# A change to a kernel

A Trainium2 kernel in Tile. Each change is traced through the code before it is run; then its result is given, and at the end why.

## The inputs

From the reference program:

~~~python
D_MODEL = 2048
BATCH = 1
SEQ = 256
DEPTH = 2
MEM_LEN = 256
HEAD_DIM = 128
MIX_W = D_MODEL
MEM_HEADS = 4
MEM_W = MEM_HEADS * HEAD_DIM
POOL_W = MIX_W - MEM_W
POOL_WINDOWS = (2, 4, 8, 16)
POOL_GROUPS = len(POOL_WINDOWS)
POOL_GC = POOL_W // POOL_GROUPS
NSA_W = MIX_W - MEM_W
NSA_HEADS = NSA_W // HEAD_DIM
NSA_KV_HEADS = 4
NSA_GROUP = NSA_HEADS // NSA_KV_HEADS
NSA_KV_W = NSA_KV_HEADS * HEAD_DIM
CMP_LEN = 32
CMP_STRIDE = 16
CMP_HID = 256
SEL_LEN = 64
SEL_TOPK = 16
WINDOW = 512
Q_CHUNK = 32
ROT_DIM = HEAD_DIM // 4
ROPE_THETA = 500000.0
NORM_EPS = 1e-6
FORCE_SCORE = 1e4
NEG_INF = -1e30
kernel_name = "yoco_pool_nsa_memory_hybrid"
_drawn_inputs = setup_inputs
def setup_inputs(seed: int = 0) -> dict:
    key = jax.random.key(seed)
    ks = jax.random.split(key, 20)
    n_a = DEPTH // 2
    n_b = DEPTH - n_a
    f32 = jnp.float32
    def w(k, shape, fan_in):
        return jax.random.normal(k, shape, f32) * (fan_in ** -0.5)
    def gain(k, shape):
        return 1.0 + 0.05 * jax.random.normal(k, shape, f32)
    x = jax.random.normal(ks[0], (BATCH, SEQ, D_MODEL), f32)
    mem = jax.random.normal(ks[1], (BATCH, MEM_LEN, D_MODEL), f32)
    offs = jax.random.randint(ks[2], (BATCH, 1), 0, 1024, dtype=jnp.int32)
    positions = (offs + jnp.arange(SEQ, dtype=jnp.int32)[None, :]).astype(jnp.int32)
    b_in_w = 2 * NSA_W + 3 * NSA_HEADS + 2 * MEM_W
    return {
        "x": x,
        "mem": mem,
        "positions": positions,
        "norm_g": gain(ks[3], (DEPTH, D_MODEL)),
        "mem_norm_g": gain(ks[4], (DEPTH, D_MODEL)),
        "w_mem_kv": w(ks[5], (DEPTH, D_MODEL, 2 * MEM_W), D_MODEL),
        "w_out": w(ks[6], (DEPTH, MIX_W, D_MODEL), MIX_W),
        "a_w_in": w(ks[7], (n_a, D_MODEL, 2 * POOL_W + 2 * MEM_W), D_MODEL),
        "a_w_pool": w(ks[8], (n_a, POOL_GROUPS, POOL_GC, POOL_GC), POOL_GC),
        "a_pool_scale": gain(ks[9], (n_a, POOL_W)),
        "b_w_in": w(ks[10], (n_b, D_MODEL, b_in_w), D_MODEL),
        "kv_norm_g": gain(ks[11], (D_MODEL,)),
        "w_kv": w(ks[12], (D_MODEL, 6 * NSA_KV_W), D_MODEL),
        "cmp_pe": 0.1 * jax.random.normal(ks[13], (2, CMP_LEN, HEAD_DIM), f32),
        "cmp_w1": w(ks[14], (2, CMP_LEN * HEAD_DIM, CMP_HID), CMP_LEN * HEAD_DIM),
        "cmp_w2": w(ks[15], (2, CMP_HID, HEAD_DIM), CMP_HID),
        "final_g": gain(ks[16], (D_MODEL,)),
    }
def setup_inputs(seed=0):
    import zlib
    import numpy as np
    out = dict(_drawn_inputs(seed))
    spreads = {}
    factors = {'mem_norm_g': 8.0, 'kv_norm_g': 8.0, 'cmp_pe': 4.576}
    for name, (base, spread) in spreads.items():
        noise = np.random.default_rng([zlib.crc32(name.encode()), seed]).standard_normal(out[name].shape)
        drawn = base * np.exp(spread * noise) if base else spread * noise
        out[name] = __import__('jax').numpy.asarray(drawn.astype(out[name].dtype))
    for name, factor in factors.items():
        out[name] = (out[name] * factor).astype(out[name].dtype)
    return out
~~~

## The kernel

This version passes the check below. Parts that the changes do not touch are left out, as marked.

~~~python
import math
from collections import deque
import numpy as np
import concourse.bass as bass
import concourse.tile as tile
from concourse import mybir
from concourse._compat import with_exitstack
F32 = mybir.dt.float32
F32R = mybir.dt.float32r
BF16 = mybir.dt.bfloat16
I32 = mybir.dt.int32
AF = mybir.ActivationFunctionType
ALU = mybir.AluOpType
AX = mybir.AxisListType
PSUM = bass.MemoryType.PSUM
DRAM = bass.MemoryType.DRAM
P = 128
S = 256
D = 2048
KT = D // P
HD = 128
SCALE = HD ** -0.5
EPS = 1e-6
NEG = -2.0 ** 100
POOL_WINDOWS = (2, 4, 8, 16)
NCMP = 15
MAGIC = 12582912.0
C_ID = 0
C_BT = C_ID + 128
BT_W = 144 + 128
C_M1 = C_BT + 4 * BT_W
C_MC = C_M1 + 256
C_RV = C_MC + 32
C_INV = C_RV + 2
C_N = C_INV + 16
def const_array():
    c = np.zeros((P, C_N), np.float32)
    c[:, C_ID:C_ID + 128] = np.eye(P, dtype=np.float32)
    t = np.arange(S)
    for gi, win in enumerate(POOL_WINDOWS):
        s_ = np.arange(S)[:, None]
        b = ((s_ <= t) & (s_ > t - win)) / np.minimum(t + 1, win) - (s_ == t)
        o = C_BT + gi * BT_W
        c[:, o:o + 144] = b[:128, :144]
        c[:, o + 144:o + BT_W] = b[128:, 128:]
    p = np.arange(P)[:, None]
    c[:, C_M1:C_M1 + 256] = np.where(np.arange(256)[None, :] <= p + 128, 0.0, NEG)
    n = np.arange(16)[None, :]
    for a in range(2):
        ok = (n < NCMP) & (16 * n + 31 <= p + 128 * a)
        c[:, C_MC + 16 * a:C_MC + 16 * a + 16] = np.where(ok, 0.0, NEG)
        c[:, C_RV + a] = (p[:, 0] + 128 * a) >= 31
    c[:, C_INV:C_INV + 16] = (500000.0 ** (-np.arange(16, dtype=np.float64) * 2.0 / 32)).astype(np.float32)[None, :]
    return c
@with_exitstack
def tile_trunk(ctx, tc, x, mem, positions, norm_g, mem_norm_g, w_mem_kv, w_out, a_w_in, a_w_pool,
               a_pool_scale, b_w_in, kv_norm_g, w_kv, cmp_pe, cmp_w1, cmp_w2, final_g, consts, out):
    nc = tc.nc
    V, A, G, T = nc.vector, nc.scalar, nc.gpsimd, nc.tensor
    def pool(name, bufs, **kw):
        return ctx.enter_context(tc.tile_pool(name=name, bufs=bufs, **kw))
    cp = pool("cp", 1)
    big = pool("big", 2)
    wr = pool("wr", 4)
    wsp = pool("wsp", 3)
    kvp = pool("kvp", 1)
    wk = pool("wk", 2)
    sm = pool("sm", 4)
    pj = pool("pj", 4, space=PSUM)
# ... lines 70 to 72 left out
    def f32(ap):
        return ap.bitcast(F32)
    bg = deque()
    def pump():
        moved, i = False, 0
        while i < len(bg):
            gen, beside = bg[i]
            if i and not beside:
                break
            try:
                next(gen)
                moved, i = True, i + 1
            except StopIteration:
                del bg[i]
        return moved
    def flush(upto=None):
        while bg and (upto is None or any(g is upto for g, _ in bg)):
            pump()
    def later(gen, beside=False):
        bg.append((gen, beside))
        return gen
    def natural():
        return wk.tile([P, 2, 512], F32, name="nat", tag="nat", bufs=3)
    def pst(name):
        return ms.tile([P, 512], F32, name=name, tag="ms")
    def qpair():
        return [wk.tile([P, S], F32R, name=f"q{i}", tag="q", bufs=8) for i in range(2)]
    def split_scaled(hi, lo, src, scale):
        A.activation(hi, src, AF.Copy, scale=scale)
        V.scalar_tensor_tensor(lo, src, scale, f32(hi), op0=ALU.mult, op1=ALU.subtract)
    def split(hi, lo, src, eng=None):
        A.copy(hi, src)
        (eng or V).tensor_tensor(out=lo, in0=src, in1=f32(hi), op=ALU.subtract)
    def mm3(o, s, m, start, stop, **kw):
        T.matmul(o, s[0], m[1], start=start, stop=False, **kw)
        T.matmul(o, s[0], m[0], start=False, stop=False, **kw)
        T.matmul(o, s[1], m[0], start=False, stop=stop, **kw)
    def wload(src, gain=None, dst=None):
        a, n = src.shape[1], src.shape[2]
        raw = wr.tile([P, 1024], F32, name="raw")[:, 0:a * n].rearrange("p (a n) -> p a n", n=n)
        nc.sync.dma_start(raw, src)
        wh, wl = dst or [wsp.tile([P, 1024], F32R, name=z)[:, 0:a * n].rearrange("p (a n) -> p a n", n=n)
# ... lines 115 to 121 left out
    def project(w, c0, nw, xs, gain=None, groups=None, pp=None, done=True, pre=None):
        wv = w.rearrange("(kt p) n -> p kt n", p=P)
        fresh = pp is None
        if fresh:
            pp = [pj.tile([P, 512], F32, name=f"pp{s}", tag="pp")[:, 0:nw] for s in range(2)]
        groups = list(range(KT // 2)) if groups is None else groups
        for i, kg in enumerate(groups):
            if pre:
                pre(kg)
            wt = wload(wv[:, 2 * kg:2 * kg + 2, c0:c0 + nw], gain[:, 2 * kg:2 * kg + 2] if gain is not None else None)
            for a in range(2):
                k = 2 * kg + a
                first = fresh and i == 0 and a == 0
                last = done and i == len(groups) - 1 and a == 1
                for s in range(2):
                    r = slice(s * P, (s + 1) * P)
                    mm3(pp[s], [z[:, r] for z in xs[k]], [z[:, a, :] for z in wt], first, last)
            pump()
        return pp
    def rstd_of(ss, name):
        n = ss.shape[1]
        v = cp.tile([P, n], F32, name=name + "_v")
        V.reduce_sum(v, ss, axis=AX.X)
        V.tensor_scalar(v, v, 1.0 / D, EPS, op0=ALU.mult, op1=ALU.add)
        r = cp.tile([P, n], F32, name=name)
        G.tensor_tensor(out=r, in0=v, in1=mhalf.to_broadcast([P, n]), op=ALU.pow)
        return r
    def big_pair(name):
        h = big.tile([P, KT, S], F32R, name=name + "h", tag="bigh")
        l = big.tile([P, KT, S], F32R, name=name + "l", tag="bigl")
        return [(h[:, k, :], l[:, k, :]) for k in range(KT)]
    def square_sum(src, acc):
        jk = wk.tile([P, 512], BF16, name="sqj", tag="sqj", bufs=1)[:, 0:src.shape[1]]
        A.activation(jk, src, AF.Square, accum_out=acc)
    def two_T(nat, k0, dst, gain=None):
        ps = pst("psT").rearrange("p (a s) -> p a s", s=S)
        n = len(dst)
        for a in range(n):
            for t in range(2):
                T.transpose(ps[:, a, t * P:(t + 1) * P], nat[:, t, (k0 + a) * P:(k0 + a + 1) * P], ident)
        for a in range(n):
            if gain is None:
                split(*dst[a], ps[:, a, :])
            else:
                split_scaled(*dst[a], ps[:, a, :], gain[:, a:a + 1])
    def rows_scaled(pp, r, nw):
        nat = natural()
        for t in range(2):
            A.activation(nat[:, t, 0:nw], pp[t][:, 0:nw], AF.Copy, scale=r[:, t:t + 1])
        return nat
    def silu_gate(pp, r, nw):
        gn = natural()
        for t in range(2):
            A.activation(gn[:, t, 0:nw], pp[t], AF.Silu, scale=r[:, t:t + 1])
        return gn
    def values(pp, r, vv):
        for t in range(2):
            split_scaled(vv[0][:, t, :], vv[1][:, t, :], pp[t], r[:, t:t + 1])
    def keys_T(nat, hi, lo):
        for h0 in (0, 2):
            ps = pst("psH").rearrange("p (a s) -> p a s", s=S)
            for a in range(2):
                for t in range(2):
                    T.transpose(ps[:, a, t * P:(t + 1) * P], nat[:, t, (h0 + a) * P:(h0 + a + 1) * P], ident)
            split(hi[:, h0:h0 + 2, :], lo[:, h0:h0 + 2, :], ps)
            yield
    def q_T(nat, h):
        ps = pst("psQ")[:, 0:S]
        for t in range(2):
            T.transpose(ps[:, t * P:(t + 1) * P], nat[:, t, h * P:(h + 1) * P], ident)
        q = qpair()
        split(q[0], q[1], ps)
        return q
    def gate_T(gn, h):
        ps = pst("psG")[:, 0:S]
        for t in range(2):
            T.transpose(ps[:, t * P:(t + 1) * P], gn[:, t, h * P:(h + 1) * P], ident)
        gt = wk.tile([P, S], F32, name="gt", tag="gt", bufs=5)
        A.copy(gt, ps)
        return gt
    def gated_out(o, gt, yh, yl):
        y = wk.tile([P, S], F32, name="yf", tag="yf", bufs=2)
        V.tensor_tensor(out=y, in0=o, in1=gt, op=ALU.mult)
        split(yh, yl, y, G)
    def mem_attention(qn, gn, kT, vv, ys):
        qs, gt = [], []
        for h in range(4):
            qs.append(q_T(qn, h))
            if h % 2:
                yield
        pms = {}
        def scores(h):
            sc = pst("scm").rearrange("p (t m) -> p t m", m=S)
            for t in range(2):
                r = slice(t * P, (t + 1) * P)
                mm3(sc[:, t, :], [z[:, r] for z in qs[h]], [z[:, h, :] for z in kT], True, True)
            mx = sm.tile([P, 2], F32, name="mmx")
            V.reduce_max(mx, sc, axis=AX.X)
            V.tensor_scalar(mx, mx, -SCALE, None, op0=ALU.mult)
            pm = wk.tile([P, 800], F32, name="pm", tag="pm", bufs=2)[:, 0:512].rearrange("p (t m) -> p t m", m=S)
            su = sm.tile([P, 2], F32, name="msu")
            for t in range(2):
                A.activation(pm[:, t, :], sc[:, t, :], AF.Exp, bias=mx[:, t:t + 1], scale=SCALE,
                             accum_out=su[:, t:t + 1])
            V.reciprocal(su, su)
            for t in range(2):
                V.tensor_scalar(pm[:, t, :], pm[:, t, :], su[:, t:t + 1], None, op0=ALU.mult)
            pms[h] = pm
        def transposed(h):
            ps = pst("ptm").rearrange("p (a s) -> p a s", s=S)
            for m in range(2):
                for t in range(2):
                    T.transpose(ps[:, m, t * P:(t + 1) * P], pms[h][:, t, m * P:(m + 1) * P], ident)
            pt = [wk.tile([P, 2, S], F32R, name=f"pA{i}", tag=f"pA{i}") for i in range(2)]
            split(*pt, ps)
            pms[h] = pt
        def outs(h):
            o = ot.tile([P, 512], F32, name="o_m", tag="ot")[:, 0:S]
            for m in range(2):
                mm3(o, [z[:, m, h * HD:(h + 1) * HD] for z in vv], [z[:, m, :] for z in pms[h]], m == 0, m == 1)
            gated_out(o, gt[h], *ys[h])
        scores(0)
        gt.append(gate_T(gn, 0))
        yield
        scores(1)
        gt.append(gate_T(gn, 1))
        yield
        gt.append(gate_T(gn, 2))
        gt.append(gate_T(gn, 3))
        yield
        for h in range(4):
            transposed(h)
            yield
            outs(h)
            if h + 2 < 4:
                scores(h + 2)
            yield
    cst = cp.tile([P, C_N], F32, name="cst")
    ident = cst[:, C_ID:C_ID + 128]
    nc.scalar.dma_start(ident, consts[:, C_ID:C_ID + 128])
    rows = wk.tile([92, 128], F32, name="rows", tag="pm", bufs=2)
    nc.scalar.dma_start(rows[0:32, :], mem_norm_g.rearrange("l (k p) -> (l k) p", p=P))
    nc.scalar.dma_start(rows[32:64, :], norm_g.rearrange("l (k p) -> (l k) p", p=P))
    nc.scalar.dma_start(rows[64:80, :], kv_norm_g.rearrange("(k p) -> k p", p=P))
    nc.scalar.dma_start(rows[80:92, :], a_pool_scale.rearrange("o (k p) -> (o k) p", p=P))
    perow = wk.tile([64, 128], F32, name="perow", tag="pm", bufs=2)
    nc.scalar.dma_start(perow, cmp_pe.rearrange("a l d -> (a l) d"))
    mask1 = cst[:, C_M1:C_M1 + 256]
    mask0 = cst[:, C_M1 + 128:C_M1 + 256]
    invf = cst[:, C_INV:C_INV + 16]
    mhalf = cp.tile([P, 1], F32, name="mhalf")
    G.memset(mhalf, -0.5)
    posi = cp.tile([P, 3], I32, name="posi")
    G.memset(posi, 0)
    wz = wk.tile([P, 512], BF16, name="wz", tag="sqj", bufs=1)
    V.memset(wz, 0.0)
    wo = ot.tile([P, 512], F32, name="wo", tag="ot")
    for i in range(7):
        T.matmul(wo, wz[:, 0:128], wz, start=i == 0, stop=i == 6)
    cols = cp.tile([P, 160], F32, name="cols")
    tp = pst("tp_cols")
    T.transpose(tp[:, 0:92], rows, ident[:92, :92])
    T.transpose(tp[:, 92:156], perow, ident[:64, :64])
    V.tensor_copy(cols[:, 0:156], tp[:, 0:156])
    memg = [cols[:, 0:16], cols[:, 16:32]]
    ng = [cols[:, 32:48], cols[:, 48:64]]
    kvg = cols[:, 64:80]
    psc = cols[:, 80:92]
    pecol = [cols[:, 92:124], cols[:, 124:156]]
    trig = cp.tile([P, 3, 2, 32], F32, name="trig")
    def rotary_tables():
        nc.gpsimd.dma_start(cst[:, 128:], consts[:, 128:])
        nc.gpsimd.dma_start(posi[:, 0:2], positions.rearrange("o (t p) -> p (o t)", p=P))
        for g in range(4):
            nc.gpsimd.dma_start(posi[16 * g:16 * g + NCMP, 2:3],
                                positions[0, 31:31 + 16 * NCMP - 15:16].rearrange("(n o) -> n o", o=1))
        yield
        yield
        posf = cp.tile([P, 3], F32, name="posf")
        V.tensor_copy(posf, posi)
        ang = wk.tile([P, 48], F32, name="ang", tag="rp1", bufs=1)
        kk = wk.tile([P, 48], F32, name="kk", tag="rp2", bufs=1)
        for a in range(3):
            V.tensor_scalar(ang[:, 16 * a:16 * a + 16], invf, posf[:, a:a + 1], None, op0=ALU.mult)
        V.tensor_scalar(kk, ang, 1.0 / (2 * math.pi), MAGIC, op0=ALU.mult, op1=ALU.add)
        V.tensor_scalar(kk, kk, -MAGIC, None, op0=ALU.add)
        yield
        rem = 2 * math.pi
        for bits in (5, 14, 22, None):
            piece = rem if bits is None else math.floor(rem * 2 ** bits) / 2 ** bits
            rem -= piece
            V.scalar_tensor_tensor(ang, kk, -piece, ang, op0=ALU.mult, op1=ALU.add)
        V.tensor_scalar(ang, ang, 3.1415925, -3.1415925, op0=ALU.min, op1=ALU.max)
        yield
        angv = ang.rearrange("p (a j) -> p a j", j=16)
        sn = cp.tile([P, 3, 16], F32, name="sn")
        A.activation(sn, angv, AF.Sin)
        hs = cp.tile([P, 3, 16], F32, name="hs")
        A.activation(hs, angv, AF.Sin, scale=0.5)
        V.tensor_tensor(out=hs, in0=hs, in1=hs, op=ALU.mult)
        V.tensor_scalar(trig[:, :, 0, 0:16], hs, -2.0, 1.0, op0=ALU.mult, op1=ALU.add)
        V.tensor_scalar(trig[:, :, 0, 16:32], hs, -2.0, 1.0, op0=ALU.mult, op1=ALU.add)
        V.tensor_scalar(trig[:, :, 1, 0:16], sn, -1.0, None, op0=ALU.mult)
        V.tensor_copy(trig[:, :, 1, 16:32], sn)
        yield
    def rope(v, h, a0, na, np_=P):
        cb = trig[:np_, a0:a0 + na, 0, :].unsqueeze(2).to_broadcast([np_, na, h, 32])
        sl = trig[:np_, a0:a0 + na, 1, 0:16].unsqueeze(2).to_broadcast([np_, na, h, 16])
        sh = trig[:np_, a0:a0 + na, 1, 16:32].unsqueeze(2).to_broadcast([np_, na, h, 16])
        t1 = wk.tile([P, 2, 4, 32], F32, name="rp1", tag="rp1", bufs=1)[:np_, 0:na, 0:h, :]
        t2 = wk.tile([P, 2, 4, 32], F32, name="rp2", tag="rp2", bufs=1)[:np_, 0:na, 0:h, :]
        V.tensor_tensor(out=t1, in0=v[:, :, :, 0:32], in1=cb, op=ALU.mult)
        V.tensor_tensor(out=t2[:, :, :, 0:16], in0=v[:, :, :, 16:32], in1=sl, op=ALU.mult)
        V.tensor_tensor(out=t2[:, :, :, 16:32], in0=v[:, :, :, 0:16], in1=sh, op=ALU.mult)
        V.tensor_tensor(out=v[:, :, :, 0:32], in0=t1, in1=t2, op=ALU.add)
    def heads(nat, n):
        return nat[:, :, 0:n * HD].rearrange("p t (h d) -> p t h d", d=HD)
    memT = big_pair("mt")
    mn = [kvp.tile([P, 2, 2, 512], F32, name=f"mn{i}", tag=("bk", "bv")[i]) for i in range(2)]
    mv = mem[0].rearrange("(t p) d -> p t d", p=P)
    mss = cp.tile([P, 2, 4], F32, name="mss")
    def mem_chunk(c):
        return mn[c // 2][:, c % 2]
    def pre_mem(kg):
        c = kg // 2
        if kg % 2 == 0:
            nc.sync.dma_start(mem_chunk(c), mv[:, :, c * 512:(c + 1) * 512])
        two_T(mem_chunk(c), 2 * (kg % 2), memT[2 * kg:2 * kg + 2])
    def mem_squares():
        yield
        yield
        yield
        for c in range(4):
            for t in range(2):
                square_sum(mem_chunk(c)[:, t, :], mss[:, t, c:c + 1])
            yield
    sq = later(mem_squares())
    kT0 = kvp.tile([P, 2, 4, S], F32R, name="ak", tag="ak")
    v0 = kvp.tile([P, 2, 2, 512], F32R, name="av", tag="av")
    kT0, v0 = [kT0[:, i] for i in range(2)], [v0[:, i] for i in range(2)]
    pp = project(w_mem_kv[0], 0, 512, memT, memg[0], pre=pre_mem)
    flush(sq)
    rm = rstd_of(mss, "rm")
    later(keys_T(rows_scaled(pp, rm, 512), *kT0))
    x0 = big_pair("x0")
    xv = x[0].rearrange("(t p) d -> p t d", p=P)
    xss = cp.tile([P, 2, 4], F32, name="xss")
    def x_transposes():
        for c in range(4):
            xn = natural()
            nc.sync.dma_start(xn, xv[:, :, c * 512:(c + 1) * 512])
            yield
            for j in range(2):
                k = 4 * c + 2 * j
                square_sum(xn[:, j, :], xss[:, j, c:c + 1])
                two_T(xn, 2 * j, x0[k:k + 2], ng[0][:, k:k + 2])
                yield
    later(rotary_tables())
    xt = later(x_transposes())
    pp = project(w_mem_kv[0], 512, 512, memT, memg[0])
    values(pp, rm, v0)
    kT1 = kvp.tile([P, 2, 4, S], F32R, name="bk", tag="bk")
    v1 = kvp.tile([P, 2, 2, 512], F32R, name="bv", tag="bv")
    kT1, v1 = [kT1[:, i] for i in range(2)], [v1[:, i] for i in range(2)]
    pp = project(w_mem_kv[1], 0, 512, memT, memg[1])
    later(keys_T(rows_scaled(pp, rm, 512), *kT1))
    pp = project(w_mem_kv[1], 512, 512, memT, memg[1])
    values(pp, rm, v1)
    flush()
    rx = rstd_of(xss, "rx")
    y0 = big_pair("y0")
    qn = rows_scaled(project(a_w_in[0], 3072, 512, x0), rx, 512)
    gn = silu_gate(project(a_w_in[0], 3584, 512, x0), rx, 512)
    later(mem_attention(qn, gn, kT0, v0, y0[12:]))
    def pooled(g, un, ds_, wps):
        bt = cst[:, C_BT + g * BT_W:C_BT + (g + 1) * BT_W]
        wpv = a_w_pool[0, g].rearrange("(a p) n -> p a n", p=P)
        for c in range(3):
            pool_, tags = (kvp, ("vc0", "vc1")) if c == 2 else (wk, ("pB0", "pB1"))
            dst = [pool_.tile([P, 512], F32R, name=f"wp{i}", tag=tags[i])[:, 0:384]
# ... lines 402 to 432 left out
    h1d = dr.tile([S, D], F32, name="h1d")
    h1v = h1d.rearrange("(t p) d -> p t d", p=P)
    ov = out[0].rearrange("(t p) d -> p t d", p=P)
    h1 = big_pair("h1")
    ss1 = cp.tile([P, 2, 4], F32, name="ss1")
    def h1_T(xr, c):
        yield
        for j in range(2):
            k = 4 * c + 2 * j
            two_T(xr, 2 * j, h1[k:k + 2])
            yield
# ... lines 444 to 458 left out
    bw = b_w_in[0]
    pp = project(bw, 3108, 512, h1, ng[1], groups=[0, 1, 2, 3, 4, 5], done=False)
    flush()
    pp = project(bw, 3108, 512, h1, ng[1], groups=[6, 7], pp=pp)
    r1 = rstd_of(ss1, "r1")
    nr1 = cp.tile([P, 2], F32, name="nr1")
    V.tensor_scalar(nr1, r1, -1.0, None, op0=ALU.mult)
    y1 = big_pair("y1")
    qn = rows_scaled(pp, r1, 512)
    gn = silu_gate(project(bw, 3620, 512, h1, ng[1]), r1, 512)
    later(mem_attention(qn, gn, kT1, v1, y1[12:]))
    kc = [kvp.tile([P, 4, 16], F32R, name=f"kc{i}") for i in range(2)]
    vs = kvp.tile([P, 2, 2, 512], F32R, name="vs", tag="ak")
    vw = kvp.tile([P, 2, 2, 512], F32R, name="vw", tag="av")
    vs, vw = [vs[:, i] for i in range(2)], [vw[:, i] for i in range(2)]
    vc = [kvp.tile([P, 4, HD], F32R, name=f"vc{i}", tag=f"vc{i}") for i in range(2)]
    def compress(idx, nat):
        zs = [kvp.tile([P, 32, 4, 16], F32R, name=f"z{i}", tag=("bk", "bv")[i]) for i in range(2)]
        pe = pecol[idx]
        for g in range(4):
            z = wk.tile([P, 800], F32, name="z", tag="pm", bufs=2)[:, 0:512].rearrange("p (l n) -> p l n", n=16)
            ps = pst("psC")[:, 0:S]
            for t in range(2):
                T.transpose(ps[:, t * P:(t + 1) * P], nat[:, t, g * P:(g + 1) * P], ident)
            G.memset(z[:, 16:32, 15:16], 0.0)
            pv = ps.rearrange("p (n l) -> p l n", l=16)
            V.tensor_tensor(out=z[:, 0:16, :], in0=pv, in1=pe[:, 0:16].unsqueeze(2).to_broadcast([P, 16, 16]), op=ALU.add)
            V.tensor_tensor(out=z[:, 16:32, 0:15], in0=pv[:, :, 1:16],
                            in1=pe[:, 16:32].unsqueeze(2).to_broadcast([P, 16, 15]), op=ALU.add)
            split(zs[0][:, :, g, :], zs[1][:, :, g, :], z)
            yield
        yield
        w1 = cmp_w1[idx].rearrange("(l p) n -> p l n", p=P)
        hp = ot.tile([P, 512], F32, name="hp", tag="ot")[0:64, 0:256]
        for lg in range(8):
            wt = wload(w1[:, 4 * lg:4 * lg + 4, :])
            for a in range(4):
                l = 4 * lg + a
                mm3(hp, [z[:, l, :, :] for z in zs], [z[:, a, :] for z in wt], l == 0, l == 31)
            yield
        hn = wk.tile([64, 256], F32, name="hn", tag="pm", bufs=2)
        A.activation(hn, hp, AF.Silu)
        yield
        ps = pst("hT")[:, 0:128].rearrange("p (a n) -> p a n", n=64)
        for a in range(2):
            T.transpose(ps[:, a, :], hn[:, a * P:(a + 1) * P], ident[:64, :64])
        hh = [wk.tile([P, 2, 64], F32R, name=f"hh{i}", tag=f"hh{i}", bufs=1) for i in range(2)]
        split(*hh, ps)
        w2 = wload(cmp_w2[idx].rearrange("(a p) n -> p a n", p=P))
        yield
        if idx == 0:
            o = ot.tile([P, 512], F32, name="kco", tag="ot")[0:64, 0:128]
            for a in range(2):
                mm3(o, [z[:, a, :] for z in hh], [z[:, a, :] for z in w2], a == 0, a == 1)
            kn = wk.tile([64, 128], F32, name="kn", tag="pm", bufs=2)
            V.tensor_copy(kn, o)
            rope(kn.unsqueeze(1).unsqueeze(1), 1, 2, 1, 64)
            yield
            yield
            ps = pst("kcT")[:, 0:64]
            T.transpose(ps, kn, ident[:64, :64])
            split(*kc, ps.rearrange("p (g n) -> p g n", n=16))
        else:
            o = ot.tile([P, 512], F32, name="vco", tag="ot")[0:16, :].rearrange("p (g d) -> p g d", d=HD)
            for g in range(4):
                n_ = slice(16 * g, 16 * g + 16)
                for a in range(2):
                    mm3(o[:, g, :], [z[:, a, n_] for z in hh], [z[:, a, :] for z in w2], a == 0, a == 1)
            split(vc[0][0:16], vc[1][0:16], o)
        yield
    kcn = rows_scaled(project(w_kv, 0, 512, h1, kvg), r1, 512)
    pp = project(w_kv, 512, 512, h1, kvg)
    flush()
    later(compress(0, kcn))
    vcn = rows_scaled(pp, r1, 512)
    values(project(w_kv, 1536, 512, h1, kvg), r1, vs)
    later(compress(1, vcn))
    values(project(w_kv, 2560, 512, h1, kvg), r1, vw)
    ksn = rows_scaled(project(w_kv, 1024, 512, h1, kvg), r1, 512)
    rope(heads(ksn, 4), 4, 0, 2)
    flush()
    kn = [kvp.tile([P, 4, 512], F32R, name=f"kn{i}", tag=("bk", "bv")[i]) for i in range(2)]
    later(keys_T(ksn, *[z[:, :, 0:256] for z in kn]))
    kwn = rows_scaled(project(w_kv, 2048, 512, h1, kvg), r1, 512)
    rope(heads(kwn, 4), 4, 0, 2)
    later(keys_T(kwn, *[z[:, :, 256:512] for z in kn]))
    gates = cp.tile([P, 2, 36], F32, name="gates")
    def nsa_group(g, qn, gref):
        qs, gt, pms = [], [], {}
        kcg = [z[:, g, :] for z in kc]
        def scores(h):
            q0, q1 = [z[:, 0:P] for z in qs[h]], [z[:, P:S] for z in qs[h]]
            pm = wk.tile([P, 800], F32, name="pm", tag="pm", bufs=2)
            s0 = pst("sc0")
            k0 = [z[:, g, :].rearrange("p (a m) -> p a m", m=256)[:, :, 0:128] for z in kn]
            mm3(s0[:, 0:256].rearrange("p (a m) -> p a m", m=128), q0, k0, True, True)
            mm3(s0[:, 256:272], q0, kcg, True, True)
            mm3(s0[:, 272:288], q1, kcg, True, True)
            s1 = pst("sc1")
            mm3(s1, q1, [z[:, g, :] for z in kn], True, True)
            mx = sm.tile([P, 2, 3], F32, name="nmx")
            su = sm.tile([P, 2, 3], F32, name="nsu")
            segs = [(s0[:, 0:128], 512, 128, mask0, 0, 1), (s0[:, 128:256], 640, 128, mask0, 0, 2),
                    (s0[:, 256:272], 768, 16, cst[:, C_MC:C_MC + 16], 0, 0),
                    (s0[:, 272:288], 784, 16, cst[:, C_MC + 16:C_MC + 32], 1, 0),
                    (s1[:, 0:256], 0, 256, mask1, 1, 1), (s1[:, 256:512], 256, 256, mask1, 1, 2)]
            for src, o, n, mk, t, b in segs:
                V.tensor_tensor_reduce(pm[:, o:o + n], src, mk, 1.0, -3.0e38, ALU.add, ALU.max, mx[:, t, b:b + 1])
            V.tensor_scalar(mx, mx, -SCALE, None, op0=ALU.mult)
            for src, o, n, mk, t, b in segs:
                A.activation(pm[:, o:o + n], pm[:, o:o + n], AF.Exp, bias=mx[:, t, b:b + 1], scale=SCALE,
                             accum_out=su[:, t, b:b + 1])
            cf = sm.tile([P, 2, 3], F32, name="ncf")
            V.reciprocal(cf, su)
            hd = 3 * g + h
            V.tensor_tensor(out=cf, in0=cf, in1=gates[:, :, 3 * hd:3 * hd + 3], op=ALU.mult)
            for src, o, n, mk, t, b in segs:
                V.tensor_scalar(pm[:, o:o + n], pm[:, o:o + n], cf[:, t, b:b + 1], None, op0=ALU.mult)
            pms[h] = pm
        def transposed(h):
            pm = pms[h]
            pa = pst("ptA").rearrange("p (a s) -> p a s", s=S)
            for a in range(2):
                T.transpose(pa[:, a, 0:P], pm[:, 512 + 128 * a:640 + 128 * a], ident)
                T.transpose(pa[:, a, P:S], pm[:, 256 * a:256 * a + 128], ident)
            pA = [wk.tile([P, 2, S], F32R, name=f"pA{i}", tag=f"pA{i}") for i in range(2)]
            split(*pA, pa)
            pb = pst("ptB")
            for a in range(2):
                T.transpose(pb[:, a * P:(a + 1) * P], pm[:, 256 * a + 128:256 * a + 256], ident)
                T.transpose(pb[0:16, 256 + a * P:256 + (a + 1) * P], pm[:, 768 + 16 * a:784 + 16 * a], ident)
            pB = [wk.tile([P, 512], F32R, name=f"pB{i}", tag=f"pB{i}") for i in range(2)]
            split(*[z[:, 0:256] for z in pB], pb[:, 0:256])
            split(*[z[0:16, 256:512] for z in pB], pb[0:16, 256:512])
            pms[h] = pA, pB
        def outs(h):
            pA, pB = pms[h]
            hd = 3 * g + h
            o = ot.tile([P, 512], F32, name="o_n", tag="ot")[:, 0:S]
            d_ = slice(g * HD, (g + 1) * HD)
            kw = dict(skip_group_check=True)
            mm3(o, [z[:, 0, d_] for z in vs], [z[:, 0, :] for z in pA], True, False, **kw)
            mm3(o, [z[:, 0, d_] for z in vw], [z[:, 1, :] for z in pA], False, False, **kw)
            mm3(o[:, P:S], [z[:, 1, d_] for z in vs], [z[:, 0:128] for z in pB], False, False, **kw)
            mm3(o[:, P:S], [z[:, 1, d_] for z in vw], [z[:, 128:256] for z in pB], False, False, **kw)
            mm3(o, [z[0:16, g, :] for z in vc], [z[0:16, 256:512] for z in pB], False, True, **kw)
            gated_out(o, gt[h], *y1[hd])
        def steps(n):
            for _ in range(n):
                yield
        qs += [q_T(qn, 0), q_T(qn, 1)]
        yield
        qs.append(q_T(qn, 2))
        yield
        scores(0)
        yield from steps(4)
        scores(1)
        yield from steps(3)
        while not gref:
            yield
        transposed(0)
        gt.append(gate_T(gref[0], 0))
        yield
        gt += [gate_T(gref[0], 1), gate_T(gref[0], 2)]
        yield
        outs(0)
        scores(2)
        yield from steps(2)
# ... lines 627 to 631 left out
        yield from steps(2)
        outs(2)
        yield
    groups_ = []
    for g in (3, 0, 1, 2):
        pq = project(bw, 384 * g, 420 if g == 3 else 384, h1, ng[1])
        if g == 3:
            for t in range(2):
                A.activation(gates[:, t, :], pq[t][:, 384:420], AF.Exp, scale=nr1[:, t:t + 1])
            V.tensor_scalar(gates, gates, 1.0, None, op0=ALU.add)
            V.reciprocal(gates, gates)
            for t in range(2):
                gc = gates[:, t, :].rearrange("p (h b) -> p h b", b=3)[:, :, 0]
                V.tensor_scalar(gc, gc, cst[:, C_RV + t:C_RV + t + 1], None, op0=ALU.mult)
        qn = rows_scaled(pq, r1, 384)
        rope(heads(qn, 3), 3, 0, 2)
        gref = []
        groups_.append(later(nsa_group(g, qn, gref), True))
        gref.append(silu_gate(project(bw, 1572 + 384 * g, 384, h1, ng[1]), r1, 384))
    fgv = final_g.rearrange("(o n) -> o n", o=1)
    ss2 = cp.tile([P, 2, 8], F32, name="ss2")
    V.memset(ss2, 0.0)
    hg = [kvp.tile([P, D], F32, name=f"hg{t}", tag=("ak", "av")[t]) for t in range(2)]
    early, rest = [6, 7, 5, 0, 1, 2], [4, 3]
    def residual(n_):
        xr = natural()
        nc.sync.dma_start(xr[:, :, 0:n_.stop - n_.start], h1v[:, :, n_])
        fgb = wk.tile([P, 512], F32, name="fgb", tag="pm", bufs=2)[:, 0:n_.stop - n_.start]
        nc.sync.dma_start(fgb, fgv[:, n_].to_broadcast([P, n_.stop - n_.start]))
        return xr, fgb
    def finish(pp_, xr, fgb, n_, t, part):
        w_ = n_.stop - n_.start
        V.tensor_tensor(out=xr[:, t, 0:w_], in0=pp_, in1=xr[:, t, 0:w_], op=ALU.add)
        square_sum(xr[:, t, 0:w_], ss2[:, t, part:part + 1])
        V.tensor_tensor(out=hg[t][:, n_], in0=xr[:, t, 0:w_], in1=fgb, op=ALU.mult)
    def store(t):
        r2 = rstd_of(ss2[:, t:t + 1, :], f"r2_{t}")
        for i, (o, n) in enumerate(((0, 512), (1280, 384), (512, 768), (1664, 384))):
            z = hg[t][:, o:o + n]
            if i % 2:
                A.activation(z, z, AF.Copy, scale=r2)
            else:
                V.tensor_scalar(z, z, r2, None, op0=ALU.mult)
            (nc.scalar if i % 2 else nc.sync).dma_start(ov[:, t, o:o + n], z)
    cn = [slice(512 * c, 512 * c + 512) for c in range(3)] + [slice(1536, 1792), slice(1792, 2048)]
    flush(groups_[2])
    p0 = project(w_out[1], 0, 512, y1, groups=early, done=False)
    p1 = project(w_out[1], 512, 512, y1, groups=early, done=False)
    flush()
    p0 = project(w_out[1], 0, 512, y1, groups=rest, pp=p0)
    z0 = residual(cn[0])
    for t in range(2):
        finish(p0[t], *z0, cn[0], t, 0)
    p1 = project(w_out[1], 512, 512, y1, groups=rest, pp=p1)
    z1 = residual(cn[1])
    for t in range(2):
        finish(p1[t], *z1, cn[1], t, 1)
    lw = [big.tile([P, KT, 256], F32R, name=f"lw{i}", tag=("bigh", "bigl")[i]) for i in range(2)]
    wv = w_out[1].rearrange("(kt p) n -> p kt n", p=P)
    def last_weights():
        for kq in range(4):
            k_ = slice(4 * kq, 4 * kq + 4)
            wload(wv[:, k_, cn[4]], dst=[z[:, k_, :] for z in lw])
            yield
            yield
# ... lines 697 to 707 left out
    for t in range(2):
        p4 = pj.tile([P, 512], F32, name="p4", tag="pp")[:, 0:256]
        r = slice(t * P, (t + 1) * P)
        for k in range(KT):
            mm3(p4, [z[:, r] for z in y1[k]], [z[:, k, :] for z in lw], k == 0, k == KT - 1)
        finish(p4, *z4, cn[4], t, 4)
        store(t)
_INS = ['x', 'mem', 'positions', 'norm_g', 'mem_norm_g', 'w_mem_kv', 'w_out', 'a_w_in', 'a_w_pool',
        'a_pool_scale', 'b_w_in', 'kv_norm_g', 'w_kv', 'cmp_pe', 'cmp_w1', 'cmp_w2', 'final_g']
_OUTS = [((1, 256, 2048), 'float32')]
def kernel(**inputs):
    import concourse.bacc as _bacc
    from concourse.bass_utils import run_bass_kernel_spmd as _run
    nc = _bacc.Bacc("TRN2", target_bir_lowering=False, num_devices=1)
    arrays, args = {}, []
    arrs = [(n, np.ascontiguousarray(inputs[n])) for n in _INS] + [("consts", const_array())]
    for name, a in arrs:
        arrays[f"in_{name}_dram"] = a
        args.append(nc.dram_tensor(f"in_{name}_dram", a.shape, mybir.dt.from_np(a.dtype), kind="ExternalInput").ap())
    for i, (shape, dtype) in enumerate(_OUTS):
        dt = mybir.dt.from_np(np.dtype(dtype))
        args.append(nc.dram_tensor(f"out_{i}_dram", shape, dt, kind="ExternalOutput").ap())
    with tile.TileContext(nc) as tc:
        tile_trunk(tc, *args)
    r = _run(nc, [arrays], core_ids=[0])
    got = tuple(r.results[0][f"out_{i}_dram"] for i in range(len(_OUTS)))
    return got[0]
~~~

## The check

Each version is built for the chip and then run in the instruction-level simulator with its race detector on. The run must end, and the outputs must be finite and agree with the reference within bounds. A version can fail by a data race, a semaphore race, a deadlock, NaN or inf, wrong values, a read of memory that it has not written, or a refusal by the build. The simulator fills memory that was never written with NaN and refuses most reads of bytes that still belong to an earlier tile. Tile gives a tile its slot at its first write; tiles of one tag take their slots in the order in which the code first writes them, while other ready work may be reordered; a deadlock over slots is found when the kernel is built. The race detector takes semaphore waits and drains, with what follows from them, as order. Queue order serves between TensorE's matmuls and transposes, except in the row-tile case below; on another engine it does not order a compute instruction's write after an earlier compute instruction's read, whatever the distance. It also counts as data races, when nothing orders them, two engines on one PSUM bank and 32-partition quadrant, reads included; two matmuls from different row tiles of one tiling mode into one bank and quadrant; and two Pool instructions in which different Q7 cores both read or both write the same 16 partitions, the cores being counted from each operand's start partition. A wait on an engine's compute instruction covers its earlier compute instructions. Most reads of SBUF or PSUM bytes last written under another tensor's name are refused, padding included.

## Change 1, to the kernel above

~~~diff
--- before.py
+++ after.py
@@ -25,8 +25,7 @@
 POOL_WINDOWS = (2, 4, 8, 16)
 NCMP = 15
 MAGIC = 12582912.0
-C_ID = 0
-C_BT = C_ID + 128
+C_BT = 0
 BT_W = 144 + 128
 C_M1 = C_BT + 4 * BT_W
 C_MC = C_M1 + 256
@@ -35,7 +34,6 @@
 C_N = C_INV + 16
 def const_array():
     c = np.zeros((P, C_N), np.float32)
-    c[:, C_ID:C_ID + 128] = np.eye(P, dtype=np.float32)
     t = np.arange(S)
     for gi, win in enumerate(POOL_WINDOWS):
         s_ = np.arange(S)[:, None]
@@ -52,9 +50,12 @@
         c[:, C_RV + a] = (p[:, 0] + 128 * a) >= 31
     c[:, C_INV:C_INV + 16] = (500000.0 ** (-np.arange(16, dtype=np.float64) * 2.0 / 32)).astype(np.float32)[None, :]
     return c
+def first_array(inputs):
+    rows = [np.asarray(inputs[n]).reshape(-1, P) for n in ("mem_norm_g", "norm_g", "kv_norm_g", "a_pool_scale", "cmp_pe")]
+    return np.ascontiguousarray(np.concatenate([np.eye(P, dtype=np.float32)] + [r.T for r in rows], axis=1))
 @with_exitstack
-def tile_trunk(ctx, tc, x, mem, positions, norm_g, mem_norm_g, w_mem_kv, w_out, a_w_in, a_w_pool,
-               a_pool_scale, b_w_in, kv_norm_g, w_kv, cmp_pe, cmp_w1, cmp_w2, final_g, consts, out):
+def tile_trunk(ctx, tc, x, mem, positions, w_mem_kv, w_out, a_w_in, a_w_pool, b_w_in, w_kv, cmp_w1, cmp_w2,
+               final_g, first, consts, out):
     nc = tc.nc
     V, A, G, T = nc.vector, nc.scalar, nc.gpsimd, nc.tensor
     def pool(name, bufs, **kw):
@@ -183,7 +184,7 @@
             for a in range(2):
                 for t in range(2):
                     T.transpose(ps[:, a, t * P:(t + 1) * P], nat[:, t, (h0 + a) * P:(h0 + a + 1) * P], ident)
-            split(hi[:, h0:h0 + 2, :], lo[:, h0:h0 + 2, :], ps)
+            split(hi[:, h0:h0 + 2], lo[:, h0:h0 + 2], ps.rearrange("p a (t m) -> p a t m", m=P))
             yield
     def q_T(nat, h):
         ps = pst("psQ")[:, 0:S]
@@ -256,16 +257,15 @@
             if h + 2 < 4:
                 scores(h + 2)
             yield
+    fst = cp.tile([P, 128 + 156], F32, name="fst")
+    nc.sync.dma_start(fst, first)
+    ident, cols = fst[:, 0:128], fst[:, 128:]
+    memg = [cols[:, 0:16], cols[:, 16:32]]
+    ng = [cols[:, 32:48], cols[:, 48:64]]
+    kvg = cols[:, 64:80]
+    psc = cols[:, 80:92]
+    pecol = [cols[:, 92:124], cols[:, 124:156]]
     cst = cp.tile([P, C_N], F32, name="cst")
-    ident = cst[:, C_ID:C_ID + 128]
-    nc.scalar.dma_start(ident, consts[:, C_ID:C_ID + 128])
-    rows = wk.tile([92, 128], F32, name="rows", tag="pm", bufs=2)
-    nc.scalar.dma_start(rows[0:32, :], mem_norm_g.rearrange("l (k p) -> (l k) p", p=P))
-    nc.scalar.dma_start(rows[32:64, :], norm_g.rearrange("l (k p) -> (l k) p", p=P))
-    nc.scalar.dma_start(rows[64:80, :], kv_norm_g.rearrange("(k p) -> k p", p=P))
-    nc.scalar.dma_start(rows[80:92, :], a_pool_scale.rearrange("o (k p) -> (o k) p", p=P))
-    perow = wk.tile([64, 128], F32, name="perow", tag="pm", bufs=2)
-    nc.scalar.dma_start(perow, cmp_pe.rearrange("a l d -> (a l) d"))
     mask1 = cst[:, C_M1:C_M1 + 256]
     mask0 = cst[:, C_M1 + 128:C_M1 + 256]
     invf = cst[:, C_INV:C_INV + 16]
@@ -276,21 +276,11 @@
     wz = wk.tile([P, 512], BF16, name="wz", tag="sqj", bufs=1)
     V.memset(wz, 0.0)
     wo = ot.tile([P, 512], F32, name="wo", tag="ot")
-    for i in range(7):
-        T.matmul(wo, wz[:, 0:128], wz, start=i == 0, stop=i == 6)
-    cols = cp.tile([P, 160], F32, name="cols")
-    tp = pst("tp_cols")
-    T.transpose(tp[:, 0:92], rows, ident[:92, :92])
-    T.transpose(tp[:, 92:156], perow, ident[:64, :64])
-    V.tensor_copy(cols[:, 0:156], tp[:, 0:156])
-    memg = [cols[:, 0:16], cols[:, 16:32]]
-    ng = [cols[:, 32:48], cols[:, 48:64]]
-    kvg = cols[:, 64:80]
-    psc = cols[:, 80:92]
-    pecol = [cols[:, 92:124], cols[:, 124:156]]
+    for i in range(12):
+        T.matmul(wo, wz[:, 0:128], wz, start=i == 0, stop=i == 11)
     trig = cp.tile([P, 3, 2, 32], F32, name="trig")
     def rotary_tables():
-        nc.gpsimd.dma_start(cst[:, 128:], consts[:, 128:])
+        nc.sync.dma_start(cst, consts)
         nc.gpsimd.dma_start(posi[:, 0:2], positions.rearrange("o (t p) -> p (o t)", p=P))
         for g in range(4):
             nc.gpsimd.dma_start(posi[16 * g:16 * g + NCMP, 2:3],
@@ -337,24 +327,22 @@
     def heads(nat, n):
         return nat[:, :, 0:n * HD].rearrange("p t (h d) -> p t h d", d=HD)
     memT = big_pair("mt")
-    mn = [kvp.tile([P, 2, 2, 512], F32, name=f"mn{i}", tag=("bk", "bv")[i]) for i in range(2)]
+    mn = [kvp.tile([P, 4, 2, 256], F32, name=f"mn{i}", tag=("bk", "bv")[i]) for i in range(2)]
     mv = mem[0].rearrange("(t p) d -> p t d", p=P)
-    mss = cp.tile([P, 2, 4], F32, name="mss")
+    mss = cp.tile([P, 2, 8], F32, name="mss")
     def mem_chunk(c):
-        return mn[c // 2][:, c % 2]
+        return mn[c // 4][:, c % 4]
     def pre_mem(kg):
-        c = kg // 2
-        if kg % 2 == 0:
-            nc.sync.dma_start(mem_chunk(c), mv[:, :, c * 512:(c + 1) * 512])
-        two_T(mem_chunk(c), 2 * (kg % 2), memT[2 * kg:2 * kg + 2])
+        nc.sync.dma_start(mem_chunk(kg), mv[:, :, kg * 256:(kg + 1) * 256])
+        two_T(mem_chunk(kg), 0, memT[2 * kg:2 * kg + 2])
     def mem_squares():
-        yield
-        yield
-        yield
-        for c in range(4):
+        for _ in range(4):
+            yield
+        for c in range(8):
             for t in range(2):
                 square_sum(mem_chunk(c)[:, t, :], mss[:, t, c:c + 1])
-            yield
+            if c % 2:
+                yield
     sq = later(mem_squares())
     kT0 = kvp.tile([P, 2, 4, S], F32R, name="ak", tag="ak")
     v0 = kvp.tile([P, 2, 2, 512], F32R, name="av", tag="av")
@@ -362,7 +350,7 @@
     pp = project(w_mem_kv[0], 0, 512, memT, memg[0], pre=pre_mem)
     flush(sq)
     rm = rstd_of(mss, "rm")
-    later(keys_T(rows_scaled(pp, rm, 512), *kT0))
+    later(keys_T(rows_scaled(pp, rm, 512), *[z.rearrange("p h (t m) -> p h t m", m=P) for z in kT0]))
     x0 = big_pair("x0")
     xv = x[0].rearrange("(t p) d -> p t d", p=P)
     xss = cp.tile([P, 2, 4], F32, name="xss")
@@ -384,7 +372,7 @@
     v1 = kvp.tile([P, 2, 2, 512], F32R, name="bv", tag="bv")
     kT1, v1 = [kT1[:, i] for i in range(2)], [v1[:, i] for i in range(2)]
     pp = project(w_mem_kv[1], 0, 512, memT, memg[1])
-    later(keys_T(rows_scaled(pp, rm, 512), *kT1))
+    later(keys_T(rows_scaled(pp, rm, 512), *[z.rearrange("p h (t m) -> p h t m", m=P) for z in kT1]))
     pp = project(w_mem_kv[1], 512, 512, memT, memg[1])
     values(pp, rm, v1)
     flush()
@@ -467,7 +455,7 @@
     qn = rows_scaled(pp, r1, 512)
     gn = silu_gate(project(bw, 3620, 512, h1, ng[1]), r1, 512)
     later(mem_attention(qn, gn, kT1, v1, y1[12:]))
-    kc = [kvp.tile([P, 4, 16], F32R, name=f"kc{i}") for i in range(2)]
+    kcn = kvp.tile([64, 128], F32, name="kcn")
     vs = kvp.tile([P, 2, 2, 512], F32R, name="vs", tag="ak")
     vw = kvp.tile([P, 2, 2, 512], F32R, name="vw", tag="av")
     vs, vw = [vs[:, i] for i in range(2)], [vw[:, i] for i in range(2)]
@@ -510,14 +498,8 @@
             o = ot.tile([P, 512], F32, name="kco", tag="ot")[0:64, 0:128]
             for a in range(2):
                 mm3(o, [z[:, a, :] for z in hh], [z[:, a, :] for z in w2], a == 0, a == 1)
-            kn = wk.tile([64, 128], F32, name="kn", tag="pm", bufs=2)
-            V.tensor_copy(kn, o)
-            rope(kn.unsqueeze(1).unsqueeze(1), 1, 2, 1, 64)
-            yield
-            yield
-            ps = pst("kcT")[:, 0:64]
-            T.transpose(ps, kn, ident[:64, :64])
-            split(*kc, ps.rearrange("p (g n) -> p g n", n=16))
+            V.tensor_copy(kcn, o)
+            rope(kcn.unsqueeze(1).unsqueeze(1), 1, 2, 1, 64)
         else:
             o = ot.tile([P, 512], F32, name="vco", tag="ot")[0:16, :].rearrange("p (g d) -> p g d", d=HD)
             for g in range(4):
@@ -526,10 +508,10 @@
                     mm3(o[:, g, :], [z[:, a, n_] for z in hh], [z[:, a, :] for z in w2], a == 0, a == 1)
             split(vc[0][0:16], vc[1][0:16], o)
         yield
-    kcn = rows_scaled(project(w_kv, 0, 512, h1, kvg), r1, 512)
+    kcr = rows_scaled(project(w_kv, 0, 512, h1, kvg), r1, 512)
     pp = project(w_kv, 512, 512, h1, kvg)
     flush()
-    later(compress(0, kcn))
+    later(compress(0, kcr))
     vcn = rows_scaled(pp, r1, 512)
     values(project(w_kv, 1536, 512, h1, kvg), r1, vs)
     later(compress(1, vcn))
@@ -537,56 +519,69 @@
     ksn = rows_scaled(project(w_kv, 1024, 512, h1, kvg), r1, 512)
     rope(heads(ksn, 4), 4, 0, 2)
     flush()
-    kn = [kvp.tile([P, 4, 512], F32R, name=f"kn{i}", tag=("bk", "bv")[i]) for i in range(2)]
-    later(keys_T(ksn, *[z[:, :, 0:256] for z in kn]))
+    kn = [kvp.tile([P, 4, 528], F32R, name=f"kn{i}", tag=("bk", "bv")[i]) for i in range(2)]
+    def cmp_keys():
+        ps = pst("kcT")[:, 0:64]
+        T.transpose(ps, kcn, ident[:64, :64])
+        split(*[z[:, :, 0:16] for z in kn], ps.rearrange("p (g n) -> p g n", n=16))
+        yield
+    def keys_of(off):
+        return [z[:, :, 16:528].rearrange("p g (t b m) -> p g t b m", b=2, m=128)[:, :, :, off, :] for z in kn]
+    later(cmp_keys())
+    later(keys_T(ksn, *keys_of(0)))
     kwn = rows_scaled(project(w_kv, 2048, 512, h1, kvg), r1, 512)
     rope(heads(kwn, 4), 4, 0, 2)
-    later(keys_T(kwn, *[z[:, :, 256:512] for z in kn]))
+    later(keys_T(kwn, *keys_of(1)))
     gates = cp.tile([P, 2, 36], F32, name="gates")
     def nsa_group(g, qn, gref):
         qs, gt, pms = [], [], {}
-        kcg = [z[:, g, :] for z in kc]
         def scores(h):
             q0, q1 = [z[:, 0:P] for z in qs[h]], [z[:, P:S] for z in qs[h]]
             pm = wk.tile([P, 800], F32, name="pm", tag="pm", bufs=2)
-            s0 = pst("sc0")
-            k0 = [z[:, g, :].rearrange("p (a m) -> p a m", m=256)[:, :, 0:128] for z in kn]
-            mm3(s0[:, 0:256].rearrange("p (a m) -> p a m", m=128), q0, k0, True, True)
-            mm3(s0[:, 256:272], q0, kcg, True, True)
-            mm3(s0[:, 272:288], q1, kcg, True, True)
-            s1 = pst("sc1")
-            mm3(s1, q1, [z[:, g, :] for z in kn], True, True)
+            s0, s1 = pst("sc0"), pst("sc1")
+            mm3(s0[:, 0:272], q0, [z[:, g, 0:272] for z in kn], True, True)
+            mm3(s0[:, 272:400], q1, [z[:, g, 400:528] for z in kn], True, True)
+            mm3(s1[:, 0:400], q1, [z[:, g, 0:400] for z in kn], True, True)
             mx = sm.tile([P, 2, 3], F32, name="nmx")
             su = sm.tile([P, 2, 3], F32, name="nsu")
-            segs = [(s0[:, 0:128], 512, 128, mask0, 0, 1), (s0[:, 128:256], 640, 128, mask0, 0, 2),
-                    (s0[:, 256:272], 768, 16, cst[:, C_MC:C_MC + 16], 0, 0),
-                    (s0[:, 272:288], 784, 16, cst[:, C_MC + 16:C_MC + 32], 1, 0),
-                    (s1[:, 0:256], 0, 256, mask1, 1, 1), (s1[:, 256:512], 256, 256, mask1, 1, 2)]
-            for src, o, n, mk, t, b in segs:
-                V.tensor_tensor_reduce(pm[:, o:o + n], src, mk, 1.0, -3.0e38, ALU.add, ALU.max, mx[:, t, b:b + 1])
+            half = sm.tile([P, 1], F32, name="half")
+            low = -3.0e38
+            def masked(o, n, src, mk, start, acc):
+                dst = pm[:, o:o + n]
+                if len(src.shape) == 3:
+                    dst, mk = [z.rearrange("p (a m) -> p a m", m=128) for z in (dst, mk)]
+                V.tensor_tensor_reduce(dst, src, mk, 1.0, start, ALU.add, ALU.max, acc)
+            masked(0, 16, s0[:, 0:16], cst[:, C_MC:C_MC + 16], low, mx[:, 0, 0:1])
+            masked(16, 128, s0[:, 16:144], mask0, low, mx[:, 0, 1:2])
+            masked(144, 128, s0[:, 144:272], mask0, low, mx[:, 0, 2:3])
+            masked(672, 128, s0[:, 272:400], mask0, low, half)
+            masked(272, 16, s1[:, 0:16], cst[:, C_MC + 16:C_MC + 32], low, mx[:, 1, 0:1])
+            masked(288, 256, s1[:, 16:400].rearrange("p (a m) -> p a m", m=128)[:, ::2, :], mask1, low, mx[:, 1, 1:2])
+            masked(544, 128, s1[:, 144:272], mask1[:, 0:128], half, mx[:, 1, 2:3])
+            segs = [(0, 16, 0, 0), (16, 128, 0, 1), (144, 128, 0, 2), (272, 16, 1, 0), (288, 256, 1, 1), (544, 256, 1, 2)]
             V.tensor_scalar(mx, mx, -SCALE, None, op0=ALU.mult)
-            for src, o, n, mk, t, b in segs:
+            for o, n, t, b in segs:
                 A.activation(pm[:, o:o + n], pm[:, o:o + n], AF.Exp, bias=mx[:, t, b:b + 1], scale=SCALE,
                              accum_out=su[:, t, b:b + 1])
             cf = sm.tile([P, 2, 3], F32, name="ncf")
             V.reciprocal(cf, su)
             hd = 3 * g + h
             V.tensor_tensor(out=cf, in0=cf, in1=gates[:, :, 3 * hd:3 * hd + 3], op=ALU.mult)
-            for src, o, n, mk, t, b in segs:
+            for o, n, t, b in segs:
                 V.tensor_scalar(pm[:, o:o + n], pm[:, o:o + n], cf[:, t, b:b + 1], None, op0=ALU.mult)
             pms[h] = pm
         def transposed(h):
             pm = pms[h]
             pa = pst("ptA").rearrange("p (a s) -> p a s", s=S)
             for a in range(2):
-                T.transpose(pa[:, a, 0:P], pm[:, 512 + 128 * a:640 + 128 * a], ident)
-                T.transpose(pa[:, a, P:S], pm[:, 256 * a:256 * a + 128], ident)
+                T.transpose(pa[:, a, 0:P], pm[:, 16 + 128 * a:144 + 128 * a], ident)
+                T.transpose(pa[:, a, P:S], pm[:, 288 + 256 * a:416 + 256 * a], ident)
             pA = [wk.tile([P, 2, S], F32R, name=f"pA{i}", tag=f"pA{i}") for i in range(2)]
             split(*pA, pa)
             pb = pst("ptB")
             for a in range(2):
-                T.transpose(pb[:, a * P:(a + 1) * P], pm[:, 256 * a + 128:256 * a + 256], ident)
-                T.transpose(pb[0:16, 256 + a * P:256 + (a + 1) * P], pm[:, 768 + 16 * a:784 + 16 * a], ident)
+                T.transpose(pb[:, a * P:(a + 1) * P], pm[:, 416 + 256 * a:544 + 256 * a], ident)
+                T.transpose(pb[0:16, 256 + a * P:256 + (a + 1) * P], pm[:, 272 * a:272 * a + 16], ident)
             pB = [wk.tile([P, 512], F32R, name=f"pB{i}", tag=f"pB{i}") for i in range(2)]
             split(*[z[:, 0:256] for z in pB], pb[:, 0:256])
             split(*[z[0:16, 256:512] for z in pB], pb[0:16, 256:512])
@@ -614,13 +609,14 @@
         yield from steps(4)
         scores(1)
         yield from steps(3)
+        transposed(0)
+        yield
         while not gref:
             yield
-        transposed(0)
+        yield
         gt.append(gate_T(gref[0], 0))
         yield
         gt += [gate_T(gref[0], 1), gate_T(gref[0], 2)]
-        yield
         outs(0)
         scores(2)
         yield from steps(2)
@@ -632,8 +628,8 @@
         yield from steps(2)
         outs(2)
         yield
-    groups_ = []
-    for g in (3, 0, 1, 2):
+    nsa = {}
+    def project_q(g):
         pq = project(bw, 384 * g, 420 if g == 3 else 384, h1, ng[1])
         if g == 3:
             for t in range(2):
@@ -646,8 +642,17 @@
         qn = rows_scaled(pq, r1, 384)
         rope(heads(qn, 3), 3, 0, 2)
         gref = []
-        groups_.append(later(nsa_group(g, qn, gref), True))
-        gref.append(silu_gate(project(bw, 1572 + 384 * g, 384, h1, ng[1]), r1, 384))
+        nsa[g] = later(nsa_group(g, qn, gref), True), gref
+    def project_gate(g):
+        nsa[g][1].append(silu_gate(project(bw, 1572 + 384 * g, 384, h1, ng[1]), r1, 384))
+    project_q(3)
+    project_q(0)
+    project_gate(3)
+    project_q(1)
+    project_gate(0)
+    project_q(2)
+    project_gate(1)
+    project_gate(2)
     fgv = final_g.rearrange("(o n) -> o n", o=1)
     ss2 = cp.tile([P, 2, 8], F32, name="ss2")
     V.memset(ss2, 0.0)
@@ -674,7 +679,7 @@
                 V.tensor_scalar(z, z, r2, None, op0=ALU.mult)
             (nc.scalar if i % 2 else nc.sync).dma_start(ov[:, t, o:o + n], z)
     cn = [slice(512 * c, 512 * c + 512) for c in range(3)] + [slice(1536, 1792), slice(1792, 2048)]
-    flush(groups_[2])
+    flush(nsa[1][0])
     p0 = project(w_out[1], 0, 512, y1, groups=early, done=False)
     p1 = project(w_out[1], 512, 512, y1, groups=early, done=False)
     flush()
@@ -712,15 +717,16 @@
             mm3(p4, [z[:, r] for z in y1[k]], [z[:, k, :] for z in lw], k == 0, k == KT - 1)
         finish(p4, *z4, cn[4], t, 4)
         store(t)
-_INS = ['x', 'mem', 'positions', 'norm_g', 'mem_norm_g', 'w_mem_kv', 'w_out', 'a_w_in', 'a_w_pool',
-        'a_pool_scale', 'b_w_in', 'kv_norm_g', 'w_kv', 'cmp_pe', 'cmp_w1', 'cmp_w2', 'final_g']
+_INS = ['x', 'mem', 'positions', 'w_mem_kv', 'w_out', 'a_w_in', 'a_w_pool', 'b_w_in', 'w_kv', 'cmp_w1', 'cmp_w2',
+        'final_g']
 _OUTS = [((1, 256, 2048), 'float32')]
 def kernel(**inputs):
     import concourse.bacc as _bacc
     from concourse.bass_utils import run_bass_kernel_spmd as _run
     nc = _bacc.Bacc("TRN2", target_bir_lowering=False, num_devices=1)
     arrays, args = {}, []
-    arrs = [(n, np.ascontiguousarray(inputs[n])) for n in _INS] + [("consts", const_array())]
+    arrs = [(n, np.ascontiguousarray(inputs[n])) for n in _INS]
+    arrs += [("first", first_array(inputs)), ("consts", const_array())]
     for name, a in arrs:
         arrays[f"in_{name}_dram"] = a
         args.append(nc.dram_tensor(f"in_{name}_dram", a.shape, mybir.dt.from_np(a.dtype), kind="ExternalInput").ap())
~~~

### Trace

1. Hunks, in order.
- Constants: `C_ID` goes and `C_BT = 0`; `cst` loses 128 columns.
- `first_array`: a new host array. The signature and `_INS` drop five inputs, and the signature and `arrs` add `first`.
- `keys_T`: `split` uses 4-D views.
- Prologue: tile `fst` holds `ident` and `cols`; `rows`, `perow` and their transposes go; warm-up matmuls go from 7 to 12; `cst` is loaded whole on the sync queue.
- `mn`: chunks of 256 columns; `mss` has 8 parts.
- `kcn` becomes a kept tile; `kc` goes; `kn` is 528 wide and `cmp_keys` fills 16 columns.
- `scores`/`transposed`: new column layout, new tile `half`.
- `nsa_group`: `transposed(0)` now precedes the `gref` loop.
- Group order: q3, q0, gate3, q1, gate0, q2, gate1, gate2.

2. Does `first` hold the columns the old transposes gave? The reshapes to rows of 128 give 32, 32, 16, 12 and 64 rows, 156 in all. Column 32 starts `norm_g`, 64 `kv_norm_g`, 80 the pool scale, 92 `cmp_pe`. `fst` is 128+156 = 284 wide, and the argument order ends `final_g, first, consts, out`, as the signature has it. The DMA into `fst` precedes every use of `ident`.

3. Who writes `cst` before a read? `nc.sync.dma_start(cst, consts)` in `rotary_tables` covers all columns. The next reader is `invf`, two yields later in the same generator; `pooled` and the masks follow `flush()`. Offsets are all relative to `C_BT`, so they move together. The twelve warm-up matmuls use `start` at 0 and `stop` at 11, on `wz` written by the memset.

4. Memory chunks: `mn[c // 4][:, c % 4]` is [P,2,256]. kg=0 loads columns 0:256 and transposes two blocks; kg=3 uses mn0 slot 3; kg=7 uses mn1 slot 3. Could a square precede its load? Four yields consume the pumps after kg 0..3; the pump after kg 4 takes c=0,1, and the pump after kg 7 takes c=6,7, with chunk 7 loaded by `pre(7)`. All 16 entries of `mss` are written before `rstd_of`.

5. Key layout. `z[:, :, 16:528]` splits into t, b, m = 2, 2, 128, so a head's row is cmp 0:16, sel0 16:144, win0 144:272, sel1 272:400, win1 400:528. `hi[:, h0:h0 + 2]` is [P,2,2,128], like the PSUM view; free strides 528, 256, 1 make three free dims, the rank `rope` already uses. `kT0` gets a plain split of 256.

6. `cmp_keys` reads `kcn`, which `compress(0)` wrote by `V.tensor_copy(kcn, o)` and `rope` on 64 rows; the `flush()` before `kn` finishes both compressions, so the `bk`/`bv` slots lose their `z` users first. The three key generators are not `beside`, hence run in turn; they end within the 8 pumps of the kwn projection plus the 8 of q3. Group 3 is queued after that. All 528 columns are written before `scores`.

7. Scores. s0 0:272 takes q0 against cmp, sel0, win0; s0 272:400 takes q1 against win1; s1 0:400 takes q1 against cmp, sel0, win0, sel1. The second `start=True` in the s0 bank follows a closed group; only bits are cleared, as the Trainium skill's PSUM page states, so the first data stay. Both outputs are at most 400 fp32, within a bank.

8. Masks. `s1[:, 16:400]` is three blocks; `::2` keeps sel0 and sel1, matched with `mask1` in two blocks. win0 uses `mask1[:, 0:128]`, which is all zero since column ≤ p+128; win1 uses `mask0`, causal. `half`, the win1 maximum, is written first and seeds the win0 reduction, so `mx[:, 1, 2]` covers both. Is a [P,1] seed legal? The Vector page of the Trainium skill allows per-partition scalar operands; whether this builder method takes one is not settled by the printed code. Only one input is in PSUM.

9. `pm` ranges end at 16, 144, 272, 288, 544, 800: no gap. `transposed` reads 16 and 144 for q0, 288 (sel0) and 544 (win0) for q1, 416 (sel1) and 672 (win1), then 0 and 272 for cmp. These match `vs`, `vw`, `vc` in `outs`.

10. Slots of `pm` (2 bufs) under the new order. During q0, group 3 takes steps 1..8: scores(0) at 3, scores(1) at 7. During gate3, pump 2 gives group 3 `transposed(0)`, freeing its first `pm`; group 0 starts, and pump 3 runs its scores(0) in that slot. At pump 7 group 0 runs scores(1): slots are held by group 3's head 1 and group 0's head 0. Does that wait form a cycle?

11. Group 0's `transposed(0)` comes at its step 10, pump 2 of q1. Before it the `ms` order is sc0, sc1 of the stalled scores, then `psG` of group 3, then ptA, ptB. sc0 and sc1 cannot be released until `pm` is free. With three or more `ms` banks, `psG` and then ptA, ptB pass through the third bank: their readers write `gt`, pA, pB. pA has two slots, one for group 3's head 0 and one for this, so nothing loops back. With two banks it would lock. The `ms` count is in left-out lines; `pj` takes 4 of 8 banks, leaving 4 for `ms` and `ot`.

12. Later trips: in q1, group 3 runs outs(0), then scores(2), whose `pm` waits on one of the two heads 1; its own transposition is partly hidden. Groups 1 and 2 repeat the pattern. The q tag has four pairs: group 0's second pair takes group 3's head 0 pair, already read by scores(0); its third takes head 1's.

13. Does `flush(nsa[1][0])` still cover `early`? Row blocks 0..5 and 10..15 come from groups 0, 1, 3 and memory; group 2's 6, 7, 8 lie in `rest`. Each `gref` is filled before any flush, so the `while not gref` loop ends. `nat` (3 bufs) holds a gate only until the next few pumps.

14. Space: `kn` adds 512 B, `kcn` 512, `fst` 1136, `mss` 32, `half` a little; `kc` returns 512, `cols` 640, `cst` 512. Growth is about half a KiB; the total cannot be formed because of hidden tiles.

15. Weighing: layouts, masks and writers all agree. The riskiest new access is the fourth `pm` tile, written while both slots are held; the early `transposed(0)` in group 0 releases one, provided a third `ms` bank exists. The forecast is a pass, with a deadlock over slots as the main alternative and a build refusal behind it.

Verdict before the run: it passes the check (chance of passing: 75 in 100).

### Result

The version passed the check.

## Why change 1 passed

A near version read memory that it had not written, or went out of bounds:

~~~text
RuntimeError: Attempt to read data for sbuf tensor pm_6019 (id: 985) accessed memory that's partially uninitialized
~~~

From that version to this one:

~~~diff
--- before.py
+++ after.py
@@ -555,5 +555,5 @@
             masked(16, 128, s0[:, 16:144], mask0, low, mx[:, 0, 1:2])
             masked(144, 128, s0[:, 144:272], mask0, low, mx[:, 0, 2:3])
-            masked(656, 128, s0[:, 272:400], mask0, low, half)
+            masked(672, 128, s0[:, 272:400], mask0, low, half)
             masked(272, 16, s1[:, 0:16], cst[:, C_MC + 16:C_MC + 32], low, mx[:, 1, 0:1])
             masked(288, 256, s1[:, 16:400].rearrange("p (a m) -> p a m", m=128)[:, ::2, :], mask1, low, mx[:, 1, 1:2])
~~~

The rule comes from the check and the message: every byte of `pm` that is read must have been written. The place most easily broken is the sixth segment, `(544, 256, 1, 2)`. Its softmax row is filled by two separate reductions: `masked(544, 128, s1[:, 144:272], ...)` writes 544 to 671, and `masked(672, 128, s0[:, 272:400], ...)` writes 672 to 799. Together with 0:16, 16:144, 144:272, 272:288 and 288:544 the seven writes tile all 800 columns once.

The near version starts the win1 block at 656. It then ends at 784, so columns 784 to 799 have no writer, while columns 656 to 671 are written twice. The message names `pm_6019`, "partially uninitialized". The reader is likely the `A.activation` over 544:800, the first instruction that covers those 16 columns; the message does not name it. Had the bytes been initialised, the double write would still have replaced 16 win1 scores (not run alone). In the kernel before the change, the segments starting at 0, 256, 512, 640, 768 and 784 also filled all 800 columns.

On a chip. No chip run of this version is shown, and a pass in the simulator leaves that open.

The trace in hindsight. Step 9 decides it: "no gap", ending at 800, and the later reads at 544 and 672. Its ends are those of `segs`, which are the readers; the write at 672 was never quoted. Recounted, the seven `masked` writes do cover 800 columns, so the conclusion stands, though the decisive write is closed only in part. The pass settles two doubts for this build: step 8's `[P, 1]` seed `half` is accepted, and step 11's fourth `pm` tile causes no deadlock. Step 11 rested on the left-out `ms` count; step 12 leaned on a transposition that is partly hidden; step 14 could not form a space total.

To carry over. When a scratch row is re-laid out and one read segment is filled by several writes, add up the write ranges themselves, start plus length, and compare them with the read ranges rather than trusting the segment table.
